# A change to a kernel

A Trainium2 kernel in raw Bass. Each change is traced through the code before it is run; then its result is given, and at the end why.

## The inputs

From the reference program:

~~~python
D_MODEL = 1024
BATCH = 1
SEQ = 1024
DEPTH = 2
DEC_BATCH = 8
DEC_SEQ = 4
PAST_LEN = 2048
PAGE_SIZE = 128
N_EVEN = (DEPTH + 1) // 2
N_ODD = DEPTH // 2
CONV_CH = D_MODEL // 2
CONV_W = 3
DA_HEADS = 4
DA_DIM = D_MODEL // (4 * DA_HEADS)
DA_WIDTH = 2 * DA_HEADS * DA_DIM
IN0 = 3 * CONV_CH + 3 * DA_WIDTH
ML_HEADS = 4
ML_DIM = D_MODEL // ML_HEADS
ML_CHUNK = 64
IN1 = 4 * D_MODEL + 2 * ML_HEADS
D_FF = -(-8 * D_MODEL // (3 * 256)) * 256
Q_BLOCK = 128
EPS = 1e-6
kernel_name = "hybrid_conv_diffattn_mlstm_decode_step"
_drawn_inputs = setup_inputs
def setup_inputs(seed: int = 0) -> dict:
    key = jax.random.key(seed)
    ks = jax.random.split(key, 24)
    n_pages = PAST_LEN // PAGE_SIZE
    n_used = DEC_BATCH * n_pages
    n_phys = n_used + n_used // 4
    def nrm(k, shape, scale):
        return jax.random.normal(k, shape, jnp.float32) * scale
    return {
        'x_prompt': nrm(ks[0], (BATCH, SEQ, D_MODEL), 1.0),
        'x_sample': nrm(ks[1], (DEC_BATCH, DEC_SEQ, D_MODEL), 1.0),
        'cache_k': nrm(ks[2], (N_EVEN, n_phys, PAGE_SIZE, DA_HEADS, 2 * DA_DIM), 1.0),
        'cache_v': nrm(ks[3], (N_EVEN, n_phys, PAGE_SIZE, DA_HEADS, 2 * DA_DIM), 1.0),
        'state_conv': nrm(ks[4], (N_EVEN, DEC_BATCH, CONV_W - 1, CONV_CH), 1.0),
        'state_C': nrm(ks[5], (N_ODD, DEC_BATCH, ML_HEADS, ML_DIM, ML_DIM), ML_DIM ** -0.5),
        'state_n': nrm(ks[6], (N_ODD, DEC_BATCH, ML_HEADS, ML_DIM), 1.0),
        'state_m': nrm(ks[7], (N_ODD, DEC_BATCH, ML_HEADS), 1.0),
        'page_table': jax.random.permutation(ks[8], n_phys)[:n_used].reshape(DEC_BATCH, n_pages).astype(jnp.int32),
        'norms': 1.0 + nrm(ks[9], (DEPTH, 4, D_MODEL), 0.05),
        'w_in0': nrm(ks[10], (N_EVEN, D_MODEL, IN0), D_MODEL ** -0.5),
        'conv_w0': nrm(ks[11], (N_EVEN, CONV_W, CONV_CH), CONV_W ** -0.5),
        'lam0': nrm(ks[12], (N_EVEN, 4, DA_DIM), 0.1),
        'subln_g0': 1.0 + nrm(ks[13], (N_EVEN, 2 * DA_DIM), 0.05),
        'w_out0': nrm(ks[14], (N_EVEN, D_MODEL, D_MODEL), D_MODEL ** -0.5),
        'w_in1': nrm(ks[15], (N_ODD, D_MODEL, IN1), D_MODEL ** -0.5),
        'b_if1': jnp.concatenate([nrm(ks[16], (N_ODD, ML_HEADS), 0.1),
                                  3.0 + nrm(ks[17], (N_ODD, ML_HEADS), 0.1)], axis=-1),
        'mh_g1': 1.0 + nrm(ks[18], (N_ODD, D_MODEL), 0.05),
        'w_out1': nrm(ks[19], (N_ODD, D_MODEL, D_MODEL), D_MODEL ** -0.5),
        'w_gu': nrm(ks[20], (DEPTH, D_MODEL, 2 * D_FF), D_MODEL ** -0.5),
        'w_down': nrm(ks[21], (DEPTH, D_FF, D_MODEL), D_FF ** -0.5),
    }
def setup_inputs(seed=0):
    import zlib
    import numpy as np
    out = dict(_drawn_inputs(seed))
    spreads = {}
    factors = {}
    for name, (base, spread) in spreads.items():
        noise = np.random.default_rng([zlib.crc32(name.encode()), seed]).standard_normal(out[name].shape)
        drawn = base * np.exp(spread * noise) if base else spread * noise
        out[name] = jnp.asarray(drawn.astype(out[name].dtype))
    for name, factor in factors.items():
        out[name] = (out[name] * factor).astype(out[name].dtype)
    return out
~~~

## The kernel

This version passes the check below. Parts that the changes do not touch are left out, as marked.

~~~python
import math
from contextlib import ExitStack
import concourse.bass as bass
from concourse import mybir
F32 = mybir.dt.float32
F16 = mybir.dt.float16
I32 = mybir.dt.int32
ALU = mybir.AluOpType
ACT = mybir.ActivationFunctionType
AX = mybir.AxisListType
ds = bass.ds
P = 128
# ... lines 13 to 15 left out
NB, NS = 8, 4
TS = NB * NS
T = SEQ + TS
GW = T // 3
NTT = SEQ // P + 1
# ... lines 21 to 28 left out
EPS = 1e-6
LAM_INIT = 0.8 - 0.6 * math.exp(0.0)
BIG = 1e30
MLD = 256
# ... lines 33 to 51 left out
def build(nc, x_p, x_s, cache_k, cache_v, state_conv, state_C, state_n, state_m, page_table, norms, w_in0,
# ... lines 53 to 55 left out
    with ctx:
# ... lines 57 to 65 left out
        ident = sb("ident", [P, P])
# ... lines 67 to 75 left out
        roots = sb("roots", [P, 4, NTT])
        ps = ctx.enter_context(nc.psum_tensor("ps", [P, 8, 512], F32))
# ... lines 78 to 84 left out
        def group(bank):
            return ps[:, bank:bank + 3, 0:GW]
# ... lines 87 to 90 left out
        def by3(row):
            return row.rearrange("p (g t) -> p g t", g=3)
# ... lines 93 to 105 left out
        evac = [sem("evac0"), sem("evac1")]
# ... lines 107 to 141 left out
        def load_tile(sp, c, r, src, kt, n=P, wait=True):
# ... lines 143 to 146 left out
            sp.dma_start(w_raw[:, s, 0:kt * n].rearrange("p (k n) -> p k n", k=kt), src).then_inc(w_loaded[s], 16)
        def split_hi(act, c, r, kt, n=P, first=False):
# ... lines 149 to 152 left out
            act.activation(w_split[:, s, 0, 0:kt * n], w_raw[:, s, 0:kt * n], ACT.Copy, scale=WS).then_inc(w_hi, 1)
# ... lines 154 to 158 left out
        def products(pe, c, r, x, kt, m=P, n=P, col=0, bank=None, signal=True, made=None):
            s = c % 2
            pe.wait_ge(w_ready, c + 1 + 2 * r)
            pe.wait_ge(evac[s], c // 2 + r)
# ... lines 163 to 175 left out
        GATES, QKVO, WO1 = FF0 + 60, FF0 + 61, FF0 + 93
# ... lines 177 to 180 left out
        def out_of_banks(c, r):
            return c // 2 + 1 + r
# ... lines 183 to 186 left out
        def add_squares(pool, n):
            for k in range(KD):
# ... lines 189 to 192 left out
                else:
                    pool.wait_ge(ssq_added, KD * n + k)
                    pool.tensor_tensor(ssq, ssq, sq[k % 2], ALU.add).then_inc(ssq_added, 1)
        def square(act, n, k, r, src):
            act.wait_ge(ssq_added, KD * n + k - 1 + 2 * r)
            act.activation(sq[k % 2], src, ACT.Square).then_inc(sq_ready, 1)
# ... lines 199 to 211 left out
        def act_roots(act, q, n):
            act.wait_ge(root_in, q + 1)
            act.activation(roots[:, 1, 0:n], roots[:, 0, 0:n], ACT.Abs_reciprocal_sqrt).then_inc(root_out, 1)
# ... lines 215 to 250 left out
        def dve_after(dve, chain, n, layer, which):
# ... lines 252 to 254 left out
            for k in range(KD):
                chain.link(dve.tensor_tensor(tmp[k % 2], ybuf[:, k, :], rs, ALU.mult))
                dve.scalar_tensor_tensor(hT[:, k, :], tmp[k % 2], gains[:, col + k:col + k + 1], hT[:, k, :],
                                         ALU.mult, ALU.add).then_inc(h_ready, 1)
        def dve_last(dve, chain):
            dve_roots(dve, chain, norm_q(7), norm_d(7), diag_row, T, D * EPS)
            rs = flat(root_bank(7), T).rearrange("p (a t) -> p a t", a=1)
            for a, b in ((0, 3 * P), (3 * P, 6 * P), (6 * P, T)):
                y = ybuf[:, :, a:b]
                chain.link(dve.tensor_tensor(y, y, rs[:, :, a:b].to_broadcast([P, KD, b - a]), ALU.mult))
                for k in range(KD):
                    g = gains[:, GN(1, 3) + k:GN(1, 3) + k + 1]
                    dve.scalar_tensor_tensor(hT[:, k, a:b], ybuf[:, k, a:b], g, hT[:, k, a:b], ALU.mult,
                                             ALU.add).then_inc(h_ready, 1)
# ... lines 269 to 281 left out
        def act_before(act, n, h0, m):
# ... lines 283 to 286 left out
            for k in range(KD):
                act.wait_ge(t_ready, KD * m + k + 1)
                act.activation(u[:, 0, k, :], tmp[k % 4], ACT.Copy).then_inc(u_hi, 1)
# ... lines 290 to 304 left out
        def act_project(act, c0, stage, kt_next):
            def tile(i, j, last):
                split_hi(act, c0 + j + 1, i, kt_next if last else KD)
                act.wait_ge(mm_done, at(c0 + j, i))
# ... lines 309 to 311 left out
                act.activation(yt, group(3 * ((c0 + j) % 2)), ACT.Copy,
                               scale=1 / WS).then_inc(evac[(c0 + j) % 2], 1)
                act.wait_ge(evac[(c0 + j) % 2], out_of_banks(c0 + j, i))
                act.wait_ge(ssq_added, KD * stage + j - 1 + 2 * i)
                alone(act)
                act.activation(by3(sq[j]), yt, ACT.Square).then_inc(sq_ready, 1)
# ... lines 318 to 337 left out
        def act_ffn(act, c0, layer, stage, more):
            for half_ in range(2):
                c, n0 = c0 + 30 * half_, 22 * layer + 11 * half_
                a, b = c % 2, (c + 1) % 2
                def gate_up(i, j, last):
                    split_hi(act, c + j + 1, i, KF if last else KD)
                    if j == 0:
                        act.wait_ge(mm_done, at(c, i))
                        act.wait_ge(evac[b], (c + 1) // 2 + i)
                        act.activation(by3(gate), group(3 * a), ACT.Silu, scale=1 / WS).then_inc(evac[a], 1)
                    else:
                        act.wait_ge(evac[b], out_of_banks(c + 1, i))
                        alone(act)
                        act.activation(hid[:, 0, ds(i, 1), :], one(hidf), ACT.Copy).then_inc(hid_hi, 1)
                over_pairs(act, 22, gate_up)
                def down(i, j, last):
# ... lines 354 to 357 left out
                    if half_ == 0:
                        act.wait_ge(mm_done, at(e, i))
                        alone(act)
                        act.activation(yt, group(3 * (e % 2)), ACT.Copy, scale=1 / WS).then_inc(evac[e % 2], 1)
                    else:
                        act.wait_ge(evac[e % 2], out_of_banks(e, i))
                        act.wait_ge(ssq_added, KD * stage + j - 1 + 2 * i)
                        alone(act)
                        act.activation(by3(sq[j]), yt, ACT.Square).then_inc(sq_ready, 1)
                over_pairs(act, 8, down)
        def dve_ffn(dve, c0, layer, more):
            for half_ in range(2):
                c, n0 = c0 + 30 * half_, 22 * layer + 11 * half_
                a, b = c % 2, (c + 1) % 2
                def gate_up(i, j, last):
# ... lines 373 to 376 left out
                    dve.wait_ge(evac[a], out_of_banks(c, i))
                    dve.wait_ge(hid_hi, n0 + i)
                    dve.wait_ge(hid_ready, n0 + i)
                    dve.scalar_tensor_tensor(by3(hidf), group(3 * b), 1 / WS, by3(gate),
                                             ALU.mult, ALU.mult).then_inc(evac[b], 1)
                    dve.wait_ge(evac[b], out_of_banks(c + 1, i))
# ... lines 383 to 386 left out
                def down(i, j, last):
# ... lines 388 to 394 left out
                    dve.scalar_tensor_tensor(yt, group(3 * (e % 2)), 1 / WS, yt,
                                             ALU.mult, ALU.add).then_inc(evac[e % 2], 1)
# ... lines 397 to 468 left out
        def act_proj0(act, chain):
            def qk(i, j, last):
                split_hi(act, QK + j + 1, i, KD)
                if j == 0:
                    act.wait_ge(mm_done, at(QK, i))
                    alone(act)
                    act.activation(qT[:, ds(i, 1), :].rearrange("p a (g t) -> p (a g) t", g=3), group(0), ACT.Copy,
                                   scale=1 / WS).then_inc(evac[0], 1)
            over_pairs(act, 8, qk)
            def v(i, j, last):
                split_hi(act, V + j + 1, i, KD)
                if j == 0:
                    act.wait_ge(mm_done, at(V, i))
                    alone(act)
                    act.activation(vT[:, ds(2 * i, 1), :].rearrange("p a (g t) -> p (a g) t", g=3), group(0),
                                   ACT.Copy, scale=1 / WS).then_inc(evac[0], 1)
            over_pairs(act, 4, v)
            with act.Fori(0, 2) as i:
                for m in range(6):
                    c, r = CXB + m, 3 * i
                    split_hi(act, c + 1, r, KD)
                    if m % 3 == 0:
                        act.wait_ge(mm_done, at(c, r))
                        act.wait_ge(gate_c_used, 2 * i + m // 3)
                        act.activation(by3(gate_c), group(3 * (c % 2)), ACT.Copy,
                                       scale=1 / WS).then_inc(evac[c % 2], 1)
                    if m % 3 == 2:
                        act.wait_ge(evac[c % 2], out_of_banks(c, r))
                        alone(act)
                        act.activation(mix[:, 0, ds(2 * i + m // 3, 1), :], one(y_b), ACT.Copy).then_inc(yb_hi, 1)
        def dve_proj0(dve, chain):
            def qk(i, j, last):
                split_lo(dve, QK + j + 1, i, KD)
                if j:
                    dve.wait_ge(mm_done, at(QK + 1, i))
                    dve.tensor_scalar(kT[:, ds(i, 1), :].rearrange("p a (g t) -> p (a g) t", g=3), group(3), 1 / WS,
                                      None, ALU.mult).then_inc(evac[1], 1)
            over_pairs(dve, 8, qk)
            def v(i, j, last):
                split_lo(dve, V + j + 1, i, KD)
                if j:
                    dve.wait_ge(mm_done, at(V + 1, i))
                    dve.tensor_scalar(vT[:, ds(2 * i + 1, 1), :].rearrange("p a (g t) -> p (a g) t", g=3), group(3),
                                      1 / WS, None, ALU.mult).then_inc(evac[1], 1)
            over_pairs(dve, 4, v)
            per = 2 * 7
            with dve.Fori(0, 2) as i:
                chain.enter(i, per)
                for m in range(6):
# ... lines 518 to 521 left out
                    if m % 3 == 1:
# ... lines 523 to 525 left out
                        dve.wait_ge(evac[(c - 1) % 2], out_of_banks(c - 1, r))
# ... lines 527 to 532 left out
                        dve.scalar_tensor_tensor(
                            conv_s_in[:, :, 2:6], ps[:, b + 2, SEQ - 2 * GW:GW].rearrange("p (b t) -> p b t", b=NB),
                            1 / WS, gate_c[:, SEQ:T].rearrange("p (b t) -> p b t", b=NB),
                            ALU.mult, ALU.mult).then_inc(evac[c % 2], 1)
                        dve.wait_ge(evac[c % 2], out_of_banks(c, r))
# ... lines 538 to 542 left out
                        for k in range(3):
# ... lines 544 to 552 left out
                            else:
                                chain.mark(dve.scalar_tensor_tensor(yp, xp, w, yp, ALU.mult, ALU.add))
                                dve.scalar_tensor_tensor(ys, xs, w, ys, ALU.mult, ALU.add).then_inc(gate_c_used, 1)
                    if m % 3 == 2:
# ... lines 557 to 561 left out
                        dve.scalar_tensor_tensor(by3(y_b), group(b), 1 / WS, by3(conv_y), ALU.mult,
                                                 ALU.mult).then_inc(evac[c % 2], 1)
                        dve.wait_ge(evac[c % 2], out_of_banks(c, r))
# ... lines 565 to 568 left out
        def pe_heads(pe):
            with pe.Fori(0, HEADS) as h:
                def transposes(src, n):
                    for tt in range(NTT):
                        w = P if tt < NTT - 1 else TS
                        ins = pe.transpose(ps[0:w, 4 + tt // 4, (tt % 4) * P:(tt % 4 + 1) * P],
                                           src[:, tt * P:tt * P + w], ident[:, :])
# ... lines 576 to 608 left out
                for i in range(8):
# ... lines 610 to 614 left out
                    for j in range(i + 1):
                        ins = pe.transpose(flat(4, 1024)[:, j * P:(j + 1) * P], prob[2 * (i % 2)][:, j * P:(j + 1) * P],
                                           ident[:, :])
# ... lines 618 to 623 left out
        def act_heads(act):
            with act.Fori(0, HEADS) as h:
                act.wait_ge(vk_t, 2 * h + 1)
                act.activation(v_nat, flat(4, 1024), ACT.Copy)
                act.activation(kv_s_nat[:, 1, ds(h, 1), :], ps[0:TS, 6:7, 0:P], ACT.Copy).then_inc(v_ev, 1)
# ... lines 629 to 638 left out
                def out(i):
                    act.wait_ge(pv_done, 8 * h + i + 1)
                    act.activation(att[:, i * P:(i + 1) * P], ps[:, 6 + i % 2, 0:P], ACT.Copy).then_inc(pv_ev, 1)
                for i in range(8):
# ... lines 643 to 648 left out
                    act.activation(prob_t[i % 2][:, 0:(i + 1) * P], flat(4, 1024)[:, 0:(i + 1) * P],
                                   ACT.Copy).then_inc(pt_ev, 1)
# ... lines 651 to 658 left out
                act.activation(mix[:, 0, ds(HC + h, 1), 0:SEQ], one(normed_h), ACT.Copy,
                               scale=gains[:, GS:GS + 1]).then_inc(mix_hi, 1)
        def dve_heads(dve, chain):
            per = 16 * 2 + 8 * 3 + 4
            with dve.Fori(0, HEADS) as h:
                chain.enter(h, per)
                def maxima(n):
# ... lines 666 to 668 left out
                    chain.link(dve.tensor_tensor(s[:, i * P:w], s[:, i * P:w], causal[:, :], ALU.add))
# ... lines 670 to 677 left out
                for i in range(8):
# ... lines 679 to 684 left out
                    dve.scalar_tensor_tensor(prob[a][:, 0:w], prob[a][:, 0:w], rl[:, 0:1], prob[a + 1][:, 0:w],
                                             ALU.mult, ALU.add).then_inc(w_comb, 1)
# ... lines 687 to 689 left out
                dve_roots(dve, chain, HEAD_Q + h, HEAD_D + 8 * h, diag_h, SEQ, P * EPS)
# ... lines 691 to 713 left out
        def pe_samples(pe):
            pe.wait_ge(kv_stored, 32 * HEADS)
            for b in range(NB):
                ins = pe.transpose(ps[0:TS, 7, 32 * b:32 * b + 32], smask[:, 32 * b:32 * b + 32], ident[0:TS, 0:TS])
            ins.then_inc(mask_t, 1)
            with pe.Fori(0, NB // 2) as i:
# ... lines 720 to 730 left out
                def key_page(f):
                    page_ready(f)
                    pe.wait_ge(kp_ev[f % 2], NPG * i + f // 2)
                    for h in range(HEADS):
                        ins = pe.transpose(ps[:, f % 2, h * P:(h + 1) * P], ring[:, f % RING, h * P:(h + 1) * P],
                                           ident[:, :])
# ... lines 737 to 750 left out
                def weights_t(b, half_):
# ... lines 752 to 754 left out
                    for q in range(PT_B if half_ else PT_A):
                        p = q + PT_A * half_
                        w = P if p < NPG else TS
                        ins = pe.transpose(ps[0:w, 7, q * TS:(q + 1) * TS], probs_s[b][:, p * P:p * P + w],
                                           ident[0:TS, 0:TS])
                    ins.then_inc(misc7_t, 1)
                def outputs_t(b):
# ... lines 762 to 764 left out
                    for h in range(HEADS):
                        ins = pe.transpose(ps[:, 7, 32 * h:32 * h + 32], o_nat[:, h * P:(h + 1) * P],
                                           ident[0:TS, 0:TS])
# ... lines 768 to 801 left out
        def act_samples(act):
            with act.Fori(0, NB // 2) as i:
# ... lines 804 to 811 left out
                for f in range(0, 2 * NPG, 2):
                    evac_page(act, i, f)
                    act.activation(k_page_t[0], ps[:, 0, :], ACT.Copy).then_inc(kp_ev[0], 1)
# ... lines 815 to 822 left out
            act.activation(mix[:, 0, HC:KD, SEQ:T], arena[:, 27, 0:P].rearrange("p (h t) -> p h t", h=HEADS), ACT.Copy,
                           scale=gains[:, GS:GS + 1]).then_inc(mix_hi, 1)
        def dve_samples(dve, chain):
# ... lines 826 to 833 left out
            with dve.Fori(0, NB // 2) as i:
# ... lines 835 to 854 left out
                def out(b):
                    dve.wait_ge(exps, 10 * i + 5 * (b + 1))
                    chain.link(dve.tensor_reduce(sm_rl[b], sm_sum[b], AX.X, ALU.add))
# ... lines 858 to 864 left out
                def out_t(b):
# ... lines 866 to 869 left out
                    dve.scalar_tensor_tensor(att_s[:, :, ds(8 * i + 4 * b, 4)], o[:, :, 4:8], neg_lam,
                                             o[:, :, 0:4], ALU.mult, ALU.add).then_inc(att_ready, 1)
# ... lines 872 to 878 left out
                for b in range(2):
                    bank7_done(b)
                    dve.tensor_tensor(own_s[b].rearrange("p (a t) -> p a t", a=1),
                                      ps[0:TS, 7, 0:TS].rearrange("p (a t) -> p a t", a=1),
                                      smask_n[:, ds(2 * i + b, 1), :], ALU.add).then_inc(misc7_ev, 1)
# ... lines 884 to 904 left out
            dve_roots(dve, chain, SAMPLE_Q, SAMPLE_D, arena[:, 26, P:2 * P], P, P * EPS)
# ... lines 906 to 913 left out
        q1, k1, v1, o1 = rows(8, 2), rows(10, 2), rows(12, 2), rows(14, 2)
        flat_rows = lambda a, n: rows(a, n).rearrange("p a t -> p (a t)")
        wk = flat_rows(16, 3)[:, 0:NTT * MLD].rearrange("p (c d) -> p c d", c=NTT)
        ML1 = MLD + 2
        vn = flat_rows(19, 3)[:, 0:NTT * ML1].rearrange("p (c e) -> p c e", c=NTT)
        hc = flat_rows(22, 3)[:, 0:NTT * MLD].rearrange("p (c e) -> p c e", c=NTT)
        m_bc, i_bc = arena[:, 25, :], arena[:, 27, :]
        state = [arena[:, 26, 2 * ML1 * i:2 * ML1 * (i + 1)].rearrange("p (k e) -> p k e", k=2) for i in range(2)]
        spare = flat_rows(16, 3)[:, NTT * MLD:]
        den_ = spare[:, 0:1]
        rec_ = [spare[:, 1 + i:2 + i] for i in range(2)]
        sums, neg_mean, sqs = (spare[:, 16 * i:16 * i + NTT] for i in (1, 2, 3))
        junk = spare[:, 64:64 + MLD]
# ... lines 927 to 934 left out
        wk_b = [hT[0:TS, 7, MLD * i:MLD * (i + 1)] for i in range(2)]
# ... lines 936 to 940 left out
        sel_h = sb("sel_h", [HEADS, P])
# ... lines 942 to 945 left out
        decay = sb("decay", [HEADS, 16])
        d_h = sb("d_h", [P, 16])
# ... lines 948 to 959 left out
        bc_t, bc_act, bc_dve = sem("bc_t"), sem("bc_act"), sem("bc_dve")
        kn_t, kn_ev, vn_t, vn_ev = sem("kn_t"), sem("kn_ev"), sem("vn_t"), sem("vn_ev")
# ... lines 962 to 971 left out
        mr_in, mr_out = sem("mr_in"), sem("mr_out")
        hs_ready = sem("hs_ready")
# ... lines 974 to 979 left out
        def pe_gates(pe):
            products(pe, GATES, 0, u, KD, m=HEADS, n=8, col=0, bank=0, signal=False,
                     made=lambda k: u_made(pe, 2, k))
            pe.wait_ge(evac[1], GATES // 2)
            products(pe, GATES, 0, u, KD, m=HEADS, n=8, col=HEADS, bank=3)
            pe.wait_ge(evac[0], GATES // 2 + 1)
            pe.wait_ge(rows_ready, 1)
            for k, src in enumerate((aa, we, e_row)):
                for c in range(NTT):
                    w = P if c < NTT - 1 else TS
                    ins = pe.transpose(ps[0:w, 6, (k * NTT + c) * HEADS:(k * NTT + c + 1) * HEADS],
                                       src[:, c * P:c * P + w], ident[0:HEADS, 0:HEADS])
            ins.then_inc(col_t, 1)
        def act_gates(act, chain):
            split_hi(act, QKVO, 0, KD)
            act.wait_ge(mm_done, GATES + 1)
            act.wait_ge(bif_loaded, 16)
            act.activation(by3(li), ps[0:HEADS, 0:3, 0:GW], ACT.Identity, scale=1 / WS, bias=b_if[:, 0:1])
            act.activation(by3(fx), ps[0:HEADS, 3:6, 0:GW], ACT.Identity, scale=1 / WS,
                           bias=b_if[:, 1:2]).then_inc(evac[0], 1)
# ... lines 1000 to 1005 left out
            act.activation(decay[:, :], decay[:, :], ACT.Exp)
            act.activation(e_row, mt, ACT.Exp, scale=-1.0).then_inc(rows_ready, 1)
        def dve_gates(dve, chain):
            split_lo(dve, QKVO, 0, KD)
# ... lines 1010 to 1016 left out
            dve.wait_ge(evac[0], GATES // 2 + 1)
# ... lines 1018 to 1021 left out
            chain.link(dve.tensor_tensor_scan(bc, reset, fl, 0.0, ALU.mult, ALU.add))
            chain.link(dve.tensor_tensor(aa, li, bc, ALU.subtract))
            dve.wait_ge(m0_loaded, 16)
            for c in range(8):
                m_c, a_c = m_row[:, c * P:(c + 1) * P], aa[:, c * P:(c + 1) * P]
                chain.link(dve.tensor_tensor_scan(m_c, a_c, a_c, m_prev[:, c:c + 1], ALU.max, ALU.max))
                if c < 7:
                    chain.link(dve.tensor_tensor(m_prev[:, c + 1:c + 2], bc[:, c * P + P - 1:c * P + P],
                                                 m_row[:, c * P + P - 1:c * P + P], ALU.add))
# ... lines 1031 to 1043 left out
            dve.tensor_tensor(decay[:, :], m_prev[:, :], m_last[:, :], ALU.subtract)
            chain.link(dve.tensor_tensor(mt, bc, m_row, ALU.add))
# ... lines 1046 to 1052 left out
            chain.mark(dve.memset(vn[:, :, MLD:ML1], 1.0))
            chain.sync()
        def head_src(h, m):
            return w_cols(w_in1[0], ds((m // 2) * D + (m % 2) * P + h * MLD, P))
        def act_mlstm(act, chain):
            per = 2 * NTT
# ... lines 1059 to 1069 stand in the diff
                    used = NB * h + (b - CSL + 1 if b >= CSL else 0)
                    act.wait_ge(inter_done, used)
                    act.wait_ge(cs_ready, used)
                    act.activation(cs[b % CSL][:, :, MLD:ML1], n_h[:, b, :].rearrange("p (k a) -> p k a", a=1).to_broadcast(
                        [P, 2, ML1 - MLD]), ACT.Copy).then_inc(nc_ready, 1)
                def statistics(c):
                    w = P if c < NTT - 1 else TS
                    act.wait_ge(hc_ready, NTT * h + c + 1)
                    chain.link(act.activation(junk[0:w, :], hc[0:w, c, :], ACT.Copy, accum_out=sums[0:w, c:c + 1]))
                    chain.link(act.activation(neg_mean[0:w, c:c + 1], sums[0:w, c:c + 1], ACT.Copy, scale=-1 / MLD))
                    act.activation(junk[0:w, :], hc[0:w, c, :], ACT.Square, bias=neg_mean[0:w, c:c + 1],
                                   accum_out=sqs[0:w, c:c + 1]).then_inc(stat_ready, 1)
                    act.wait_ge(stat_ready, NTT * h + c + 1)
                for m in range(8):
                    c, r_ = QKVO + m, 4 * h
                    split_hi(act, c + 1, r_, KD)
                    if m in (2, 3):
                        continue
                    act.wait_ge(mm_done, at(c, r_))
                    if m == 0:
                        act.wait_ge(hn_half, h)
# ... lines 1091 to 1099 stand in the diff
                act.activation(dec[0:TS, SEQ:SEQ + TS], dec[0:TS, SEQ:SEQ + TS], ACT.Exp,
                               scale=-1.0).then_inc(dec_ready, 1)
                for t in range(5):
                    tokens(t, hc)
# ... lines 1104 to 1108 left out
                act.wait_ge(mr_in, 2 * h + 1)
                act.activation(roots[:, 1, 0:8], roots[:, 0, 0:8], ACT.Abs_reciprocal_sqrt).then_inc(mr_out, 1)
# ... lines 1111 to 1113 left out
                act.wait_ge(mr_in, 2 * h + 2)
                act.activation(roots[0:TS, 1, 8:9], roots[0:TS, 0, 8:9], ACT.Abs_reciprocal_sqrt).then_inc(mr_out, 1)
                for k in range(2):
                    act.wait_ge(hs_t, 2 * h + k + 1)
                    alone(act)
                    act.activation(hn[:, 0, ds(2 * h + k, 1), :], one(flat(3 - 3 * k, T)), ACT.Copy,
                                   scale=g_h[:, k:k + 1]).then_inc(hn_hi, 1)
            chain.leave(HEADS)
        def pe_mlstm(pe):
            with pe.Fori(0, HEADS) as h:
                for m in range(8):
# ... lines 1125 to 1130 stand in the diff
                for src, bank in ((m_row, 0), (i_row, 3)):
                    for g in range(3):
# ... lines 1133 to 1151 stand in the diff
                pe.wait_ge(bc_act, h + 1)
                for c in range(NTT):
                    w = P if c < NTT - 1 else TS
                    for k in range(2):
                        ins = pe.matmul(ps[0:w, c // 4, (c % 4) * P:(c % 4) * P + w], k1[:, k, c * P:c * P + w],
# ... lines 1157 to 1170 stand in the diff
                    ins.then_inc(up_done, 1)
                def numerators(c):
                    if c == 0:
                        pe.wait_ge(sd_ready, h + 1)
                        pe.wait_ge(qi_ready, h + 1)
                        pe.wait_ge(vn_ev, 10 * h + 10)
# ... lines 1177 to 1183 left out
                    pe.matmul(o, sd[:, c * P:(c + 1) * P], vn[:, c, :], start=(c == 0), stop=True).then_inc(
# ... lines 1185 to 1190 left out
                pe.matmul(ps[0:TS, 2, 0:ML1], sd[0:TS, SEQ:SEQ + TS], vn[0:TS, 8, :], start=True, stop=False)
                for b in range(NB):
# ... lines 1193 to 1203 left out
                    for k in range(2):
                        ins = pe.matmul(ps[:, 3 + 2 * (b % 2) + k, 0:ML1], wk_b[b % 2][:, k * P:(k + 1) * P],
                                        vn[0:TS, 8, :], start=True, stop=True)
                    ins.then_inc(ups_done, 1)
                pe.wait_ge(hs_ready, 2 * h + 1)
                pe.wait_ge(n_made, h + 1)
                for k in range(2):
                    ins = pe.transpose(ps[0:1 + NB, 7, k * P:(k + 1) * P], n_new[:, k, :], ident[:, :])
                ins.then_inc(n_t, 1)
                for k in range(2):
                    for c in range(8):
                        pe.transpose(flat(3 - 3 * k, T)[:, c * P:(c + 1) * P], hc[:, c, k * P:(k + 1) * P], ident[:, :])
                pe.wait_ge(hs_ready, 2 * h + 2)
                alone(pe)
                for k in range(2):
                    pe.transpose(ps[:, 5 - 3 * k, 0:TS], hc[0:TS, 8, k * P:(k + 1) * P],
                                 ident[0:TS, 0:TS]).then_inc(hs_t, 1)
        def dve_mlstm(dve, chain):
            per = 3 * NTT + 2 * 4 + NB + 1
            with dve.Fori(0, HEADS) as h:
                chain.enter(h, per)
                dve.wait_ge(hn_done, h)
                dve.tensor_copy(sel_h[:, :].rearrange("p (a n) -> p a n", a=1), sel[:, ds(h, 1), :])
# ... lines 1227 to 1230 left out
                for m in range(8):
                    c, r_ = QKVO + m, 4 * h
                    split_lo(dve, c + 1, r_, KD)
                    if m in (2, 3):
                        dve.wait_ge(mm_done, at(c, r_))
# ... lines 1236 to 1253 stand in the diff
                    dve.scalar_tensor_tensor(dec[:, c * P:(c + 1) * P], m_bc[:, c * P:(c + 1) * P], a_h[:, 0, c:c + 1],
                                             dmask[:, :], ALU.subtract, ALU.max)
                dve.scalar_tensor_tensor(dec[0:TS, SEQ:SEQ + TS], m_bc[0:TS, SEQ:T], a_h[0:TS, 0, 8:9],
                                         dmask_s[:, :], ALU.subtract, ALU.max).then_inc(dx_ready, 1)
                dve.wait_ge(st_done, h + 1)
                for k in range(2):
                    ins = dve.tensor_tensor(q1[:, k, :], q1[:, k, :], i_bc, ALU.mult)
# ... lines 1261 to 1264 left out
                dve.wait_ge(kn_t, 5 * h + 5)
# ... lines 1266 to 1268 left out
                def outputs(c, bank):
                    w = P if c < NTT - 1 else TS
                    den, d_, r_ = ps[0:w, bank, MLD:MLD + 1], den_[0:w, :], rec_[c % 2][0:w, :]
                    chain.link(dve.tensor_tensor(d_, den, a_h[0:w, 2, c:c + 1], ALU.max))
                    chain.link(dve.scalar_tensor_tensor(d_, den, -1.0, d_, ALU.mult, ALU.max))
# ... lines 1274 to 1290 stand in the diff
                    if c >= 2:
                        dve.wait_ge(num_done, 8 * h + c)
                    if c == 0:
                        dve.wait_ge(state_stored, 16 * h)
                        dve.tensor_copy(state[1], up).then_inc(state_ready, 1)
                    else:
                        dve.wait_ge(state_ready, 8 * h + c)
                        dve.scalar_tensor_tensor(state[(c + 1) % 2], state[c % 2], d_h[:, c:c + 1], up, ALU.mult,
                                                 ALU.add).then_inc(state_ready, 1)
                for c in range(8):
                    next_state(c)
                    dve.wait_ge(num_done, 8 * h + c + 1)
                    outputs(c, 7 if c % 2 == 0 else 0)
                dve.wait_ge(state_ready, 8 * h + 8)
                dve.wait_ge(n_t, h)
# ... lines 1306 to 1312 stand in the diff
                    dve.tensor_scalar(wk_b[b % 2], wk[0:TS, 8, :], bmask[:, b:b + 1], None, ALU.mult).then_inc(
                        wkb_ready, 1)
                    dve.wait_ge(ups_done, NB * h + b + 1)
                    dve.wait_ge(cs_stored[b % 2], 16 * (NB // 2 * h + b // 2))
                    dve.scalar_tensor_tensor(cs_new[b % 2], cs[b % CSL], d_h[:, 8 + b:9 + b],
                                             ps[:, 3 + 2 * (b % 2):5 + 2 * (b % 2), 0:ML1], ALU.mult,
                                             ALU.add).then_inc(cs_ready, 1)
                    dve.wait_ge(cs_ready, NB * h + b + 1)
                    ins = dve.tensor_copy(n_new[:, :, 1 + b:2 + b], cs_new[b % 2][:, :, MLD:MLD + 1])
                    ins.then_inc(n_made, 1) if b == NB - 1 else chain.mark(ins)
                dve.wait_ge(inter_done, NB * h + NB)
                outputs(8, 2)
# ... lines 1325 to 1331 stand in the diff
                                                   hn[:, 0, ds(2 * h + k, 1), :], ALU.mult,
                                                   ALU.subtract).then_inc((hn_half, hn_done)[k], 1)
            chain.leave(HEADS)
        nat = arena[:, 27, :]
# ... lines 1336 to 1341 left out
        def _(sp):
            for tt in range(NTT):
                w = P if tt < NTT - 1 else TS
                src = x_p[0, tt * P:tt * P + w, :] if tt < NTT - 1 else x_s.rearrange("b t d -> (b t) d")
                sp.dma_start(arena[0:w, tt, 0:D], src).then_inc(x_loaded[tt], 16)
# ... lines 1347 to 1384 left out
            with sp.Fori(0, HEADS) as h:
                for m in range(8):
                    load_tile(sp, QKVO + m, 4 * h, head_src(h, m), KD)
# ... lines 1388 to 1398 left out
        def _(pool):
            chain = Chain(pool, pool_c)
            for t, v in ((ident, 0.0), (ones, 1.0), (causal, 0.0), (dmask, 0.0), (dmask_s, 0.0), (smask, 0.0),
# ... lines 1402 to 1407 left out
            where(ident[:, :], ALU.not_equal, 1.0, 0, [[-1, P]], 1)
# ... lines 1409 to 1434 left out
            def store_head(h):
                for ev, src, dst in ((v_ev, v_nat, v_p), (k_ev, k_nat, k_p)):
                    pool.wait_ge(ev, h + 1)
                    alone(pool)
                    pool.dma_start(dst[0, 0].rearrange("(c p) h e -> p c h e", p=P)[:, :, ds(h, 1), :],
                                   src.rearrange("p (c a e) -> p c a e", c=8, a=1)).then_inc(kv_stored, 16)
# ... lines 1441 to 1461 left out
            with pool.Fori(0, HEADS) as h:
                def state_of(a, b):
                    return a[0, b, ds(h, 1), :, :].rearrange("a (k p) e -> p (a k) e", p=P)
                def load(b):
                    pool.wait_ge(cs_ready, NB * h + (b - CSL + 1 if b >= CSL else 0))
                    alone(pool)
                    pool.dma_start(cs[b % CSL][:, :, 0:MLD], state_of(state_C, b)).then_inc(cs_loaded[b % CSL], 16)
# ... lines 1469 to 1472 left out
                pool.dma_start(state_of(C_p, 0), state[0][:, :, 0:MLD]).then_inc(state_stored, 16)
                for b in range(NB):
                    pool.wait_ge(cs_ready, NB * h + b + 1)
                    alone(pool)
                    pool.dma_start(state_of(C_s, b), cs_new[b % 2][:, :, 0:MLD]).then_inc(cs_stored[b % 2], 16)
# ... lines 1478 to 1499 left out
        def _(act):
# ... lines 1501 to 1504 left out
            for tt in range(NTT):
# ... lines 1506 to 1509 left out
                ins = act.activation(sq[tt % 2][0:w, 0:D], arena[0:w, tt, 0:D], ACT.Square,
                                     accum_out=roots[0:w, 3, tt:tt + 1])
# ... lines 1512 to 1516 left out
                act.activation(hT[:, :, tt * P:tt * P + w],
                               flat(2 * (tt % 3), 1024).rearrange("p (k t) -> p k t", t=P)[:, :, 0:w],
                               ACT.Copy).then_inc(x_ev[0], 1)
# ... lines 1520 to 1538 left out
            for tt in range(NTT):
                w = P if tt < NTT - 1 else TS
                act.wait_ge(y_t, tt + 1)
                act.activation(y_nat[0:w, tt, :], flat(3 + 2 * (tt % 2), 1024)[0:w, :], ACT.Copy).then_inc(y_ev, 1)
        @block.vector
        def _(dve):
            chain = Chain(dve, dve_c)
            chain.link(dve.memset(roots[:, :, :], 1.0))
# ... lines 1547 to 1550 left out
            dve.tensor_reduce(lam_e, lam_prod.rearrange("p (f d) -> p f d", f=2), AX.X, ALU.add).then_inc(lam_ready, 1)
# ... lines 1552 to 1554 left out
            dve.tensor_scalar(gains[:, GM:GM + 8], t[:, 64:72], math.sqrt(MLD), None, ALU.mult)
# ... lines 1556 to 1560 left out
            chain.link(dve.scalar_tensor_tensor(neg_lam, lam_e[:, 1:2], -LAM_INIT, lam_e[:, 0:1], ALU.add,
# ... lines 1562 to 1589 left out
        def _(pe):
            pe.wait_ge(const_ready, 1)
            pe.wait_ge(gain_loaded, 96)
            pe.transpose(ps[:, 7, 0:85], gains_nat, ident[0:85, 0:85])
            pe.transpose(ps[:, 7, 128:192], n_rows, ident[0:64, 0:64])
            for k in range(HC):
                ins = pe.transpose(ps[:, 7, 256 + 2 * NB * k:256 + 2 * NB * (k + 1)], sc_nat[:, k * P:(k + 1) * P],
                                   ident[0:2 * NB, 0:2 * NB])
            ins.then_inc(misc_t, 1)
            for tt in range(NTT):
# ... lines 1600 to 1603 left out
                for k in range(KD):
                    ins = pe.transpose(flat(2 * (tt % 3), 1024)[:, k * P:k * P + w],
                                       arena[0:w, tt, k * P:(k + 1) * P], ident[0:w, 0:w])
# ... lines 1607 to 1613 left out
            pe.wait_ge(evac[0], WO0 // 2)
            pe.wait_ge(evac[1], WO0 // 2)
            pe.wait_ge(mix_ready, HEADS)
            for k in range(HC):
                ins = pe.transpose(ps[0:2 + 2 * NB, 7, k * P:(k + 1) * P], conv_new[:, k, :], ident[:, :])
# ... lines 1619 to 1638 left out
            for tt in range(NTT):
# ... lines 1640 to 1643 left out
                for k in range(KD):
                    ins = pe.transpose(flat(3 + 2 * (tt % 2), 1024)[0:w, k * P:(k + 1) * P],
                                       hT[:, k, tt * P:tt * P + w], ident[:, :])
# ... lines 1647 to 1649 left out
OUTS = [(1, SEQ, D), (NB, NS, D), (1, 1, SEQ, HEADS, P), (1, 1, SEQ, HEADS, P), (1, 1, 2, CH),
        (1, 1, HEADS, MLD, MLD), (1, 1, HEADS, MLD), (1, 1, HEADS), (1, NB, NS, HEADS, P), (1, NB, NS, HEADS, P),
        (1, NB, 2, CH), (1, NB, HEADS, MLD, MLD), (1, NB, HEADS, MLD), (1, NB, HEADS)]
# ... lines 1653 to 1668 left out
~~~

## The check

Each version is built for the chip and then run in the instruction-level simulator with its race detector on. The run must end, and the outputs must be finite and agree with the reference within bounds. A version can fail by a data race, a semaphore race, a deadlock, NaN or inf, wrong values, a read of memory that it has not written, or a refusal by the build. The simulator fills memory that was never written with NaN and refuses most reads of bytes that still belong to an earlier tile.

## Change 1, to the kernel above

~~~diff
--- before.py
+++ after.py
@@ -1059,11 +1059,11 @@
             with act.Fori(0, HEADS) as h:
                 chain.enter(h, per)
                 def tokens(t, out):
-                    n = t if out is vn else 5 + t
+                    n, bank = (t, 7) if out is vn else (5 + t, 7 - t % 2)
                     act.wait_ge(vn_t, 10 * h + n + 1)
                     if t < 4:
                         act.activation(out[:, 2 * t:2 * t + 2, 0:MLD],
-                                       ps[:, 7, :].rearrange("p (a e) -> p a e", a=2), ACT.Copy).then_inc(vn_ev, 1)
+                                       ps[:, bank, :].rearrange("p (a e) -> p a e", a=2), ACT.Copy).then_inc(vn_ev, 1)
                     else:
                         act.activation(out[0:TS, 8, 0:MLD], ps[0:TS, 7, 0:MLD], ACT.Copy).then_inc(vn_ev, 1)
                 def normaliser(b):
@@ -1091,9 +1091,10 @@
                     dst = {0: q1, 4: v1, 6: o1}[m - m % 2][:, m % 2, :]
                     act.activation(by3(dst), group(3 * (c % 2)), ACT.Sigmoid if m >= 6 else ACT.Copy,
                                    scale=1 / WS).then_inc(evac[c % 2], 1)
+                tokens(0, vn)
                 act.wait_ge(bc_t, 3 * h + 1)
                 act.activation(by3(m_bc), group(0), ACT.Copy).then_inc(bc_act, 1)
-                for t in range(5):
+                for t in range(1, 5):
                     tokens(t, vn)
                 act.wait_ge(dx_ready, h + 1)
                 act.activation(dec[:, 0:SEQ], dec[:, 0:SEQ], ACT.Exp, scale=-1.0)
@@ -1125,6 +1126,17 @@
                     if m < 2:
                         pe.wait_ge((hn_half, hn_done)[m], h)
                     products(pe, QKVO + m, 4 * h, u, KD)
+                def tokens(t, src, bank, done):
+                    for tt in range(2 * t, min(2 * t + 2, NTT)):
+                        w = P if tt < NTT - 1 else TS
+                        for k in range(2):
+                            o = (tt % 2) * MLD + k * P
+                            ins = pe.transpose(ps[0:w, bank, o:o + P], src[:, k, tt * P:tt * P + w], ident[:, :])
+                    ins.then_inc(done, 1)
+                pe.wait_ge(evac[0], out_of_banks(QKVO + 5, 4 * h))
+                pe.wait_ge(evac[1], out_of_banks(QKVO + 4, 4 * h))
+                tokens(0, k1, 6, kn_t)
+                tokens(0, v1, 7, vn_t)
                 pe.wait_ge(selh_ready, h + 1)
                 pe.wait_ge(evac[0], out_of_banks(QKVO + 7, 4 * h))
                 pe.wait_ge(evac[1], out_of_banks(QKVO + 6, 4 * h))
@@ -1133,19 +1145,9 @@
                         ins = pe.matmul(ps[:, bank + g, 0:GW], sel_h[:, :], src[:, g * GW:(g + 1) * GW],
                                         start=True, stop=True)
                     ins.then_inc(bc_t, 1)
-                pe.matmul(ps[:, 6, 0:16], sel_h[:, :], decay[:, :], start=True, stop=True).then_inc(bc_t, 1)
-                def tokens(t, src, bank, done):
-                    for tt in range(2 * t, min(2 * t + 2, NTT)):
-                        w = P if tt < NTT - 1 else TS
-                        for k in range(2):
-                            o = (tt % 2) * MLD + k * P
-                            ins = pe.transpose(ps[0:w, bank, o:o + P], src[:, k, tt * P:tt * P + w], ident[:, :])
-                    ins.then_inc(done, 1)
-                for t in range(5):
-                    if t == 0:
-                        pe.wait_ge(bc_dve, 2 * h + 2)
-                    else:
-                        pe.wait_ge(kn_ev, 5 * h + t)
+                pe.matmul(ps[:, 5, 400:416], sel_h[:, :], decay[:, :], start=True, stop=True).then_inc(bc_t, 1)
+                for t in range(1, 5):
+                    pe.wait_ge(kn_ev, 5 * h + t)
                     tokens(t, k1, 6, kn_t)
                     pe.wait_ge(vn_ev, 10 * h + t)
                     tokens(t, v1, 7, vn_t)
@@ -1157,14 +1159,19 @@
                                         q1[:, k, c * P:c * P + w], start=(k == 0), stop=(k == 1))
                 ins.then_inc(st_done, 1)
                 for t in range(5):
-                    pe.wait_ge(vn_ev, 10 * h + 5 + t)
-                    tokens(t, o1, 7, vn_t)
+                    if t == 1:
+                        pe.wait_ge(kn_ev, 5 * h + 5)
+                    else:
+                        pe.wait_ge(vn_ev, 10 * h + 5 + max(t - 1, 0))
+                    tokens(t, o1, 7 - t % 2, vn_t)
                 pe.wait_ge(kn_ev, 5 * h + 5)
                 pe.wait_ge(vn_ev, 10 * h + 5)
-                pe.wait_ge(bc_dve, 2 * h + 1)
+                pe.wait_ge(bc_dve, 2 * h + 2)
                 def update(c):
                     if c >= 2:
                         pe.wait_ge(state_ready, 8 * h + c - 1)
+                    if c == 1:
+                        pe.wait_ge(vn_ev, 10 * h + 10)
                     for k in range(2):
                         ins = pe.matmul(ps[:, 3 + 2 * (c % 2) + k, 0:ML1], wk[:, c, k * P:(k + 1) * P], vn[:, c, :],
                                         start=True, stop=True)
@@ -1236,18 +1243,20 @@
                         dve.tensor_scalar(by3(k1[:, m % 2, :]), group(3 * (c % 2)), MLD ** -0.5 / WS, None,
                                           ALU.mult).then_inc(evac[c % 2], 1)
                 dve.wait_ge(selh_ready, h + 1)
-                dve.wait_ge(bc_t, 3 * h + 2)
-                dve.tensor_copy(by3(i_bc), group(3)).then_inc(bc_dve, 1)
-                dve.wait_ge(bc_t, 3 * h + 3)
-                dve.tensor_copy(d_h[:, :], ps[:, 6, 0:16]).then_inc(bc_dve, 1)
-                dve.wait_ge(bc_dve, 2 * h + 2)
-                for t in range(5):
+                def weighted_keys(t):
                     dve.wait_ge(kn_t, 5 * h + t + 1)
                     for tt in range(2 * t, min(2 * t + 2, NTT)):
                         w = P if tt < NTT - 1 else TS
                         ins = dve.tensor_scalar(wk[0:w, tt, :], ps[0:w, 6, (tt % 2) * MLD:(tt % 2 + 1) * MLD],
                                                 a_h[0:w, 1, tt:tt + 1], None, ALU.mult)
                     ins.then_inc(kn_ev, 1)
+                weighted_keys(0)
+                dve.wait_ge(bc_t, 3 * h + 3)
+                dve.tensor_copy(by3(i_bc), group(3)).then_inc(bc_dve, 1)
+                dve.tensor_copy(d_h[:, :], ps[:, 5, 400:416]).then_inc(bc_dve, 1)
+                dve.wait_ge(bc_dve, 2 * h + 2)
+                for t in range(1, 5):
+                    weighted_keys(t)
                 dve.wait_ge(bc_act, h + 1)
                 dve.wait_ge(vn_t, 10 * h + 5)
                 for c in range(8):
@@ -1274,17 +1283,18 @@
                     chain.link(dve.reciprocal(r_, d_))
                     dve.scalar_tensor_tensor(hc[0:w, c, :], ps[0:w, bank, 0:MLD], r_, hc[0:w, c, :], ALU.mult,
                                              ALU.mult).then_inc(hc_ready, 1)
-                def normed(c0, c1, w, n):
+                def variances(c0, c1, w):
                     dve.wait_ge(stat_ready, NTT * h + c1)
+                    dve.tensor_scalar(roots[0:w, 0, c0:c1], sqs[0:w, c0:c1], MLD * EPS, None, ALU.add).then_inc(
+                        mr_in, 1)
+                def deviations(c0, c1, w, n):
                     x, y, z = (roots[0:w, i, c0:c1] for i in range(3))
-                    dve.tensor_scalar(x, sqs[0:w, c0:c1], MLD * EPS, None, ALU.add).then_inc(mr_in, 1)
                     dve.wait_ge(mr_in, 2 * h + n + 1)
                     dve.wait_ge(mr_out, 2 * h + n + 1)
                     newton(dve, chain, x, y, z)
-                    for c in range(c0, c1):
-                        ins = dve.tensor_scalar(hc[0:w, c, :], hc[0:w, c, :], neg_mean[0:w, c:c + 1],
-                                                roots[0:w, 2, c:c + 1], ALU.add, ALU.mult)
-                    ins.then_inc(hs_ready, 1)
+                def scaled(c, w):
+                    return dve.tensor_scalar(hc[0:w, c, :], hc[0:w, c, :], neg_mean[0:w, c:c + 1],
+                                             roots[0:w, 2, c:c + 1], ALU.add, ALU.mult)
                 def next_state(c):
                     dve.wait_ge(up_done, 8 * h + c + 1)
                     up = ps[:, 3 + 2 * (c % 2):5 + 2 * (c % 2), 0:ML1]
@@ -1306,7 +1316,13 @@
                 chain.mark(dve.tensor_copy(n_new[:, :, 0:1], state[0][:, :, MLD:MLD + 1]))
                 for b in range(NB):
                     if b == 2:
-                        normed(0, 8, P, 0)
+                        variances(0, 8, P)
+                    if b == 3:
+                        deviations(0, 8, P, 0)
+                    for c in (2 * b - 8, 2 * b - 7) if b >= 4 else ():
+                        ins = scaled(c, P)
+                    if b == NB - 1:
+                        ins.then_inc(hs_ready, 1)
                     if b >= 2:
                         dve.wait_ge(ups_done, NB * h + b - 1)
                     dve.wait_ge(kn_ev, 5 * h + 5)
@@ -1325,7 +1341,9 @@
                 dve.wait_ge(n_t, h + 1)
                 dve.wait_ge(n_stored, 32 * h)
                 dve.tensor_copy(n_nat, ps[0:1 + NB, 7, 0:MLD]).then_inc(n_ev, 1)
-                normed(8, 9, TS, 1)
+                variances(8, 9, TS)
+                deviations(8, 9, TS, 1)
+                scaled(8, TS).then_inc(hs_ready, 1)
                 for k in range(2):
                     dve.wait_ge(hn_hi, 2 * h + k + 1)
                     dve.scalar_tensor_tensor(hn[:, 1, ds(2 * h + k, 1), :], one(flat(3 - 3 * k, T)), g_h[:, k:k + 1],
~~~

### Trace

Step 1, the hunks in order.
- ACT `tokens` selects `bank`: 7 for `vn`, `7 - t % 2` for `hc`.
- ACT runs `tokens(0, vn)` before the `bc_t` wait; the rest are t = 1..4.
- PE `tokens` moves up. Its t = 0 calls (k1 to bank 6, v1 to bank 7) come after two `evac` waits and before `selh_ready`.
- PE puts the decay broadcast in `ps[:, 5, 400:416]` instead of bank 6; the loop starts at 1 and loses its `bc_dve` wait.
- The PE o1 transposes alternate banks 7 and 6 with new waits; `bc_dve` becomes `2 * h + 2`; `update(1)` waits for `vn_ev`.
- DVE gets `weighted_keys`; trip 0 precedes the broadcast copies, and one `bc_t` wait goes.
- `normed` is split into `variances`, `deviations` and `scaled`, spread over b = 2..7, with a tail for chunk 8.

Step 2, ACT bank choice. `n, bank = (t, 7) if out is vn else (5 + t, 7 - t % 2)` is a choice between two tuples. For `hc`, t = 0,1,2,3 give banks 7,6,7,6. At t = 4 the else branch reads bank 7, and PE's `7 - t % 2` is also 7. Both sides agree.

Step 3, are k1 and v1 complete before the early transposes? The waits pair `evac[0]` with QKVO+5 and +7, so QKVO is odd. m = 2,4,6 use banks 3-5 and `evac[1]`; m = 3,5,7 use banks 0-2 and `evac[0]`. `out_of_banks` returns the count including that tile. The waits at QKVO+5 and QKVO+4 therefore cover v1 from ACT, and counts reached only after DVE's k1 increments at m = 2,3. k1 and v1 are both in SBUF.

Step 4, are banks 6 and 7 free at that point? In trip h ≥ 1 the last bank 6 users are odd `update` calls and odd b in the ups matmuls, with DVE reading. Bank 7 last held the `n_t` transposes, read into `n_nat`. PE's m = 1 product waits for `hn_done` h, which DVE increments after all of these. ScalarE and VectorE queues are strict FIFO by the Trainium skill's TensorE page, so those reads lie behind it. In trip 0, bank 6 held the gate columns from `pe_gates`. Their reader is in left-out lines; a reader in `dve_gates`, or in the lines before the m loop, precedes the DVE increment at m = 2 that PE needs. The removed ordering through `selh_ready` is thus replaced for such a reader.

Step 5, can the early part deadlock? PE issues the m = 7 product, waits for evacs 4 and 5 (ACT does these inside its m loop), and transposes. It then waits for evacs 6 and 7, also inside ACT's m loop and before `tokens(0, vn)`. ACT's new call needs `vn_t` = 10h+1, already issued. DVE's `weighted_keys(0)` needs `kn_t` = 5h+1, issued before PE waits for anything of this head's broadcasts. `selh_ready` keeps its place on DVE ahead of it. There is no cycle here.

Step 6, destinations of the early evacuation. `vn[:, 0:2]` and `wk[:, 0:2]` were last read by PE in the previous head's state and ups matmuls, and PE has since signalled this head's `vn_t` and `kn_t`. DVE's own `wk_b` reads take `wk[0:TS, 8, :]`, not chunks 0:2. The scalar `a_h[:, 1, tt]` is made in lines not printed; the removed `bc_t` wait added only PE's own wait on `selh_ready`, and DVE still waits for that directly.

Step 7, the decay move. GW = 1056/3 = 352, so the i_row group occupies bank 5 columns 0:352, and 400:416 is disjoint and below 512. Does `start=True` damage the i_row result? The skill's PSUM page says it clears bits over the bank, not data, and the i_row group is already finished. Does DVE read bank 5 while PE writes decay there? The old wait of `3 * h + 2` would have allowed it. The new code waits for `3 * h + 3` before either copy, which closes the collision. `evac[1]` at QKVO+6 precedes the write.

Step 8, leaving bank 5. PE waits for `bc_dve` = 2h+2 before `update(0)`, covering both copies. The scores write banks 0-2 behind `bc_act`. DVE waits for 2h+2 itself before later uses of `i_bc` and `d_h`.

Step 9, k and v trips 1..4. For t = 1, PE waits for `kn_ev` 5h+1 and `vn_ev` 10h+1; at t = 4, 5h+4 and 10h+4. Each is the evacuation of the preceding use. DVE makes five `kn_ev` increments, ACT five for vn.

Step 10, o1 trips. t = 0, bank 7: `vn_ev` 10h+5, all v copies done. t = 1, bank 6: `kn_ev` 5h+5, keys done. t = 2, bank 7: 10h+6, o trip 0 out. t = 3, bank 6: 10h+7, trip 1 out. t = 4, bank 7: 10h+8, trip 2 out. No bank is overwritten early, and reads and writes alternate on different banks.

Step 11, bank 6 after o1. `update(1)` writes banks 3+2 = 5 and 6. ACT may still be reading bank 6 for trip 3. The line `pe.wait_ge(vn_ev, 10 * h + 10)` under `c == 1` stops it. `update(0)` touches only 3 and 4. Could that wait hang? ACT reaches the o trips after `dx_ready`, which DVE gives after `bc_act` and `vn_t` 10h+5; neither depends on an update. Bank 7 numerators already wait for 10h+10.

Step 12, splitting `normed`. At b = 2 `mr_in` becomes 2h+1 and ACT takes its roots; at b = 3 DVE waits for `mr_out`. DVE's b = 2 body now runs before that wait, which removes a stall and adds no dependence. ACT's order in lines 1104-1113 is partly hidden, but `mr_in` arrives at the same place as before. The number of chain links is unchanged, so `per` still holds.

Step 13, scaling. b = 4..7 give c = (0,1), (2,3), (4,5), (6,7): each of the eight once. At b = 7 `ins` is `scaled(7)`, and it takes the increment before `ins` is reassigned. The final Newton result was formerly read immediately by the same instruction; the reader is now later. `neg_mean` columns 0:8 are not touched by statistics(8), which writes column 8 only. Each `hc` chunk was read by ACT before `stat_ready`.

Step 14, `hs_ready`. PE waits for 2h+1 only after its loop over b, while DVE gives it at the top of b = 7, before the last `wkb_ready`; PE can still serve b = 7. The second increment comes from `scaled(8, TS)`, after `stat_ready` 9h+9 and `mr_out` 2h+2. PE's wait for 2h+2 matches.

Step 15, weighing. No fault follows from the printed lines. The riskiest new access is the o1 transpose in bank 6 against `update(1)`, closed by the `vn_ev` wait for 10h+10; next is the decay in bank 5, closed by the `bc_t` wait for 3h+3. The remaining doubt is in the hidden readers of bank 6 and the order in ACT's hidden lines. The forecast is a pass.

Verdict before the run: it passes the check (chance of passing: 88 in 100).

### Result

The version passed the check.

## Why change 1 passed

A near version failed with a data race:

~~~text
PsumBankConflict: PSUM bank conflict (core 0): DVE READ(ps) and the earlier PE WRITE(ps) both use PSUM bank 5, partitions 0-31, and nothing orders them: the earlier instruction is PE instruction #9871 and engine DVE is only synchronized with PE instructions through #9870.
Prior Instruction I-11371 :  PE Matmult out=[dt.float32@ps_set+2960:[[4096, 128], [1, 16]]] in=[dt.float32@decay_set:[[16, 4], [1, 16]], dt.float32@sel_h_set:[[128, 4], [1, 128]]] start_tensor_calc=True stop_tensor_calc=True tile_size=(32, 128) tile_position=(0, 0)  update:S[bc_t]++1
[cut]
~~~

From that version to this one:

~~~diff
--- before.py
+++ after.py
@@ -1252,7 +1252,6 @@
                     ins.then_inc(kn_ev, 1)
                 weighted_keys(0)
-                dve.wait_ge(bc_t, 3 * h + 2)
+                dve.wait_ge(bc_t, 3 * h + 3)
                 dve.tensor_copy(by3(i_bc), group(3)).then_inc(bc_dve, 1)
-                dve.wait_ge(bc_t, 3 * h + 3)
                 dve.tensor_copy(d_h[:, :], ps[:, 5, 400:416]).then_inc(bc_dve, 1)
                 dve.wait_ge(bc_dve, 2 * h + 2)
~~~

The easiest place to break was bank 5. The passing kernel put the decay broadcast in bank 6, so DVE could copy `group(3)` (banks 3 to 5) after `bc_t` 3h+2, while PE still wrote decay. The change writes it with `pe.matmul(ps[:, 5, 400:416], ...)`. `i_row` fills only columns 0:352 of bank 5, so no bytes overlap. But the rule is by bank and quadrant: the PSUM skill page says disjoint columns of one bank × quadrant still collide, and the message reports exactly that kind of conflict.

The near version waited for 3h+2 before `dve.tensor_copy(by3(i_bc), group(3))`. The message names a PE write at offset 2960 = 5·512 + 400, 16 wide, from `decay`, updating `bc_t`. DVE was synchronized only through #9870, one instruction short of #9871. The DVE reader is the `i_bc` copy: it reads bank 5 behind 3h+2 alone, and the `d_h` copy already had the 3h+3 wait.

This version has `dve.wait_ge(bc_t, 3 * h + 3)` before both copies, so the third increment, which the decay matmul carries, must arrive first. On the other side, `pe.wait_ge(bc_dve, 2 * h + 2)` holds `update(0)` and all later writes of bank 5 until both copies are done. Bank 6 is likewise kept from `update(1)` during the o1 evacuation by `pe.wait_ge(vn_ev, 10 * h + 10)`; a version without that wait is not run.

On a chip. No chip run of this version is shown, and a pass in the simulator leaves that open.

The trace in hindsight. The forecast was right. Step 7 decided it: it asked whether DVE reads bank 5 during the decay write and closed it with 3h+3, the wait that the near version had only after the `i_bc` copy.

Step 6 has two slips. "last read by PE in the previous head's state and ups matmuls": the ups matmuls read `wk_b` and `vn[0:TS, 8, :]`, not chunks 0:2; the numerators also read `vn[:, c, :]`. "added only PE's own wait on `selh_ready`": PE's broadcasts also stood behind the `evac` waits for QKVO+7 and QKVO+6. Neither changes the result.

The making of `a_h`, the reader of the gate columns in bank 6 (step 4) and ACT's order (step 12) rested on left-out lines; the simulator's pass settles these doubts for the simulator.

To carry over. When a small matmul result moves into unused columns of a PSUM bank that another engine reads, check that the reader's wait covers the new write's own semaphore increment, since disjoint columns of one bank and quadrant still conflict.
